# A change to a kernel

A Trainium2 kernel in Tile. Each change is traced through the code before it is run; then its result is given, and at the end why.

## The inputs

From the reference program:

~~~python
D_MODEL = 1024
BATCH = 1
SEQ = 1024
DEPTH = 1
DEC_BATCH = 1
DEC_SEQ = 256
PAST_LEN = 128
GRID_W = 64
GDN_HEADS = 4
GDN_DK = 128
GDN_DV = 128
CONV_K = 5
CHUNK = 64
ATT_HEADS = 4
ATT_KV_HEADS = 2
ATT_HD = 128
ATT_GROUP = ATT_HEADS // ATT_KV_HEADS
Q_BLOCK = 128
ROPE_THETA = 10000.0
D_FF = 4 * D_MODEL
EPS = 1e-6
GDN_QK = GDN_HEADS * GDN_DK
GDN_VW = GDN_HEADS * GDN_DV
GDN_CONV_W = 2 * GDN_QK + GDN_VW
ATT_Q = ATT_HEADS * ATT_HD
ATT_KV = ATT_KV_HEADS * ATT_HD
MIX_WIDTH = GDN_VW + ATT_Q
IN_SIZES = (GDN_CONV_W, GDN_VW, GDN_HEADS, GDN_HEADS, GDN_HEADS, GDN_HEADS, ATT_Q, ATT_KV, ATT_KV)
IN_WIDTH = sum(IN_SIZES)
kernel_name = "hybrid_bidir_gdn_axial_gqa_encoder"
_drawn_inputs = setup_inputs
def setup_inputs(seed: int = 0) -> dict:
    key = jax.random.key(seed)
    ks = jax.random.split(key, 20)
    f32 = jnp.float32
    def gain(k, shape):
        return 1.0 + 0.1 * jax.random.normal(k, shape, f32)
    dt = jnp.exp(jax.random.uniform(ks[6], (DEPTH, 2, GDN_HEADS), f32, math.log(0.001), math.log(0.1)))
    dt_bias = dt + jnp.log(-jnp.expm1(-dt))
    A_log = jnp.log(jax.random.uniform(ks[7], (DEPTH, 2, GDN_HEADS), f32, 1.0, 16.0))
    return {
        "x_prompt": jax.random.normal(ks[0], (BATCH, SEQ, D_MODEL), f32),
        "x_sample": jax.random.normal(ks[1], (DEC_BATCH, DEC_SEQ, D_MODEL), f32),
        "norm_mix_pre": gain(ks[2], (DEPTH, D_MODEL)),
        "w_in": jax.random.normal(ks[3], (DEPTH, D_MODEL, IN_WIDTH), f32) * D_MODEL ** -0.5,
        "conv_w": jax.random.normal(ks[4], (DEPTH, CONV_K, GDN_CONV_W), f32) * CONV_K ** -0.5,
        "A_log_f": A_log[:, 0],
        "A_log_b": A_log[:, 1],
        "dt_bias_f": dt_bias[:, 0],
        "dt_bias_b": dt_bias[:, 1],
        "gdn_norm_w": gain(ks[8], (DEPTH, GDN_DV)),
        "q_norm_w": gain(ks[9], (DEPTH, ATT_HD)),
        "k_norm_w": gain(ks[10], (DEPTH, ATT_HD)),
        "w_out": jax.random.normal(ks[11], (DEPTH, MIX_WIDTH, D_MODEL), f32) * MIX_WIDTH ** -0.5,
        "norm_mix_post": gain(ks[12], (DEPTH, D_MODEL)),
        "norm_mlp_pre": gain(ks[13], (DEPTH, D_MODEL)),
        "w_up": jax.random.normal(ks[14], (DEPTH, D_MODEL, D_FF), f32) * D_MODEL ** -0.5,
        "w_down": jax.random.normal(ks[15], (DEPTH, D_FF, D_MODEL), f32) * D_FF ** -0.5,
        "norm_mlp_post": gain(ks[16], (DEPTH, D_MODEL)),
    }
def setup_inputs(seed=0):
    import zlib
    import numpy as np
    out = dict(_drawn_inputs(seed))
    spreads = {}
    factors = {'q_norm_w': 3.855, 'k_norm_w': 3.766}
    for name, (base, spread) in spreads.items():
        noise = np.random.default_rng([zlib.crc32(name.encode()), seed]).standard_normal(out[name].shape)
        drawn = base * np.exp(spread * noise) if base else spread * noise
        out[name] = __import__('jax').numpy.asarray(drawn.astype(out[name].dtype))
    for name, factor in factors.items():
        out[name] = (out[name] * factor).astype(out[name].dtype)
    return out
~~~

## The kernel

This version passes the check below. Parts that the changes do not touch are left out, as marked.

~~~python
import math
from contextlib import ExitStack
import numpy as np
import concourse.bass as bass
import concourse.tile as tile
from concourse import mybir
F32 = mybir.dt.float32
F32R = mybir.dt.float32r
BF16 = mybir.dt.bfloat16
I32 = mybir.dt.int32
AF = mybir.ActivationFunctionType
ALU = mybir.AluOpType
AX = mybir.AxisListType
PSUM = bass.MemoryType.PSUM
DRAM = bass.MemoryType.DRAM
DM = 1024
NT = 10
TOK = 1280
NPR = 8
H = 4
KD = 8
FF = 4096
# ... lines 23 to 35 stand in the diff
    "a2 a2 a3 a3 a7 a7"
)
def consts():
    idx = np.arange(128)
    ident = np.eye(128, dtype=np.float32)
    lt = (idx[:, None] < idx[None, :]).astype(np.float32)
    le = (idx[:, None] <= idx[None, :]).astype(np.float32)
    cst = np.concatenate([ident, lt, lt.T, le, le.T], axis=1)
    t = np.arange(1024)
    inv = 10000.0 ** (-np.arange(32, dtype=np.float64) / 32)
    row = inv[:, None] * (t // 64)[None, :]
    col = inv[:, None] * (t % 64)[None, :]
    cos = np.concatenate([np.cos(row)] * 2 + [np.cos(col)] * 2)
    sin = np.concatenate([-np.sin(row), np.sin(row), -np.sin(col), np.sin(col)])
    rope = np.stack([cos, sin], axis=1).astype(np.float32)
    return np.ascontiguousarray(cst), np.ascontiguousarray(rope)
def build(ctx, tc, I, O):
    nc = tc.nc
    V, S, G, T, SP = nc.vector, nc.scalar, nc.gpsimd, nc.tensor, nc.sync
    def pool(name, bufs=1, side=None, space=None):
        kw = {}
        if side:
            kw["side"] = side
        if space is not None:
            kw["space"] = space
        return tc.tile_pool(name=name, bufs=bufs, **kw)
    def f32(ap):
        return ap.bitcast(F32)
    def split(hi, lo, src, heng=None, leng=None):
        (S.copy if heng is None else heng)(hi, src)
        (V if leng is None else leng).tensor_tensor(lo, src, f32(hi), ALU.subtract)
    def rsqrt(p, out, ss, n, inv_n, tag, x_out=None):
# ... lines 68 to 71 left out
        V.tensor_scalar(x, ss, inv_n, EPS, ALU.mult, ALU.add)
        V.tensor_scalar(xh, x, -0.5, None, ALU.mult)
        V.tensor_scalar(t.bitcast(I32), x.bitcast(I32), 1, None, ALU.logical_shift_right)
        V.tensor_scalar(y.bitcast(I32), t.bitcast(I32), -1.0, MAGIC, ALU.mult, ALU.add)
        for i in range(3):
# ... lines 77 to 81 left out
            V.scalar_tensor_tensor(out if i == 2 else y, t, 1.5, y, ALU.add, ALU.mult)
    const = ctx.enter_context(pool("const"))
    gcs = ExitStack()
    gc = gcs.enter_context(pool("gc", side="right"))
    ps = ctx.enter_context(pool("ps", space=PSUM))
    pst = ExitStack()
    ps2 = [pst.enter_context(pool("ps2", space=PSUM))]
    dr = ctx.enter_context(pool("dr", space=DRAM))
    eps = const.tile([128, 1], F32, name="eps")
    G.memset(eps, EPS)
    z_d = dr.tile([TOK, 512], F32, name="z_d")
    aqkv_d = [dr.tile([128, TOK], F32, name=f"aqkv{j}_d") for j in range(6)]
    arot_d = [dr.tile([128, TOK], F32, name=f"arot{j}_d") for j in range(8)]
    scale = 128.0 ** -0.5
    og_d = dr.tile([TOK, 512], F32, name="og_d")
    vis_d = [dr.tile([128, NT, 9, 128], F32, name=f"vis{h}_d") for h in range(H)]
    oT_d = dr.tile([128, NT, 4, 128], F32, name="oT_d")
    x1_d = dr.tile([TOK, DM], F32, name="x1_d")
    def mm_tile(name="mm"):
        return ps.tile([128, 512], F32, tag="mm", name=name, bufs=3)
    def b_tile(tag, bufs, own=None):
# ... lines 103 to 105 left out
    tr_tile = b_tile("tr", 2, ps)
    tq_tile = b_tile("tq", 1)
    iv_tile = b_tile("iv", 1)
    at_tile = b_tile("at", 1)
    ch_tile = b_tile("ch", 2)
    po_tile = b_tile("po", 1)
    pd_tile = b_tile("pd", 3)
    def x_rows(t):
        return I["x_prompt"][t * 128:(t + 1) * 128] if t < NPR else I["x_sample"][(t - NPR) * 128:(t - NPR + 1) * 128]
    def y_rows(t):
        return O["y_prompt"][t * 128:(t + 1) * 128] if t < NPR else O["y_sample"][(t - NPR) * 128:(t - NPR + 1) * 128]
    tstack = ExitStack()
    tp_ = tstack.enter_context(pool("tp"))
    hstack = ExitStack()
    hp = hstack.enter_context(pool("hp"))
    h_hi = hp.tile([128, KD, TOK], F32R, name="h_hi")
    h_lo = hp.tile([128, KD, TOK], F32R, name="h_lo")
    gates = gc.tile([128, NT, 16], F32, name="gates")
    nstack = ExitStack()
    xp = nstack.enter_context(pool("xp", side="right"))
    xstack = ExitStack()
    xs = xstack.enter_context(pool("xs", side="right"))
    def x_load(t):
        x = xs.tile([128, DM], F32, tag="x", name="x", bufs=3)
        SP.dma_start(out=x, in_=x_rows(t))
        return x
    x = x_load(0)
    ident = const.tile([128, 128], F32, name="ident")
    SP.dma_start(out=ident, in_=I["c_cst"][:, 0:128])
    wpre = xs.tile([128, DM], F32, name="wpre")
    SP.dma_start(out=wpre, in_=I["norm_mix_pre"].partition_broadcast(128))
    def to_T(p, xn, d_hi, d_lo, t):
        for g in range(2):
            tp = tr_tile("xt")
            for k in range(4):
                T.transpose(tp[:, k * 128:(k + 1) * 128], xn[:, (g * 4 + k) * 128:(g * 4 + k + 1) * 128], ident)
            src = tp.rearrange("p (k c) -> p k c", k=4)
            hi = d_hi[:, g * 4:g * 4 + 4, t * 128:(t + 1) * 128]
            lo = d_lo[:, g * 4:g * 4 + 4, t * 128:(t + 1) * 128]
            split(hi, lo, src)
    def x_proc(t, x):
        junk = xs.tile([128, DM], F32, tag="junk", name="junk", bufs=1)
        ss = xs.tile([128, 1], F32, tag="ss", name="ss", bufs=3)
        S.activation(junk, x, AF.Square, accum_out=ss)
        rs = xs.tile([128, 1], F32, tag="rs", name="rs", bufs=3)
        rsqrt(xs, rs, ss, 1, 1.0 / DM, "n0")
        xn = xs.tile([128, DM], F32, tag="xn", name="xn", bufs=2)
        V.scalar_tensor_tensor(xn, x, rs, wpre, ALU.mult, ALU.mult)
        to_T(xs, xn, h_hi, h_lo, t)
    w_in = I["w_in"]
    def load_block(segs):
        wts = []
        for k in range(KD):
            raw = xp.tile([128, 512], F32, tag="wraw", name="wraw", bufs=4)
            o = 0
            for c0, n in segs:
                SP.dma_start(out=raw[:, o:o + n], in_=w_in[k * 128:(k + 1) * 128, c0:c0 + n])
                o += n
            whi = xp.tile([128, 512], F32R, tag="whi", name="whi", bufs=8)
            wlo = xp.tile([128, 512], F32R, tag="wlo", name="wlo", bufs=8)
            split(whi, wlo, raw, leng=G)
            wts.append((whi, wlo))
        return wts
    def nat_mm(t, wts):
        tk = slice(t * 128, (t + 1) * 128)
        pm = mm_tile("pn")
        for k in range(KD):
            whi, wlo = wts[k]
            T.matmul(pm, lhsT=h_hi[:, k, tk], rhs=whi, start=(k == 0), stop=False)
            T.matmul(pm, lhsT=h_hi[:, k, tk], rhs=wlo, start=False, stop=False)
            T.matmul(pm, lhsT=h_lo[:, k, tk], rhs=whi, start=False, stop=(k == KD - 1))
        return pm
    def nat_z(t, wts):
        tk = slice(t * 128, (t + 1) * 128)
        pm = nat_mm(t, wts)
        th = xp.tile([128, 512], F32, tag="th", name="th", bufs=2)
        S.activation(th, pm, AF.Tanh, scale=0.5)
        zs = xp.tile([128, 4, 128], F32, tag="zs", name="zs", bufs=2)
        V.scalar_tensor_tensor(zs.rearrange("p a b -> p (a b)"), th, 1.0, pm, ALU.add, ALU.mult)
        G.tensor_tensor(zs, zs, gw[:, None, :].to_broadcast([128, 4, 128]), ALU.mult)
        SP.dma_start(out=z_d[tk], in_=zs.rearrange("p a b -> p (a b)"))
# ... lines 187 to 189 left out
    SP.dma_start(out=gw, in_=I["gdn_norm_w"].partition_broadcast(128))
    G.tensor_scalar(gw, gw, 0.5, None, ALU.mult)
# ... lines 192 to 196 left out
    SP.dma_start(out=incl, in_=I["c_cst"][:, 384:640].rearrange("p (a b) -> p a b", a=2))
    m_le, m_ge = incl[:, 0], incl[:, 1]
    strict = gc.tile([128, 2, 128], F32R, name="strict")
    G.dma_start(out=strict, in_=I["c_cst"][:, 128:384].rearrange("p (a b) -> p a b", a=2))
# ... lines 201 to 203 left out
    V.tensor_copy(identr, ident)
# ... lines 205 to 207 left out
    G.memset(ones1, 1.0)
# ... lines 209 to 213 left out
    SP.dma_start(out=rows, in_=I["conv_w"].rearrange("k (c p) -> (k c) p", p=128))
    nrow = xp.tile([2, 2, 128], F32, name="nrow")
    for i, nm in enumerate(("q_norm_w", "k_norm_w")):
        SP.dma_start(out=nrow[i:i + 1, 0], in_=I[nm][None, :])
# ... lines 218 to 220 left out
    pw = tr_tile("pw")
    T.transpose(pw[:, 0:60], rows, ident[0:60, 0:60])
    for i in range(2):
        T.transpose(pw[:, 64 + 2 * i:66 + 2 * i], nrow[:, i], ident[0:2, 0:2])
# ... lines 225 to 227 left out
    gw_raw = xp.tile([128, KD, 16], F32, name="gw_raw")
    SP.dma_start(out=gw_raw, in_=w_in[:, 2048:2064].rearrange("(k p) c -> p k c", p=128))
    gw2 = xp.tile([128, KD, 32], F32R, name="gw2")
    split(gw2[:, :, 0:16], gw2[:, :, 16:32], gw_raw)
    for t0, n in ((0, 512), (512, 512), (1024, 256)):
        pg = mm_tile("pg")
        for k in range(KD):
            T.matmul(pg[0:32, :n], lhsT=gw2[:, k], rhs=h_hi[:, k, t0:t0 + n], start=(k == 0), stop=False)
        for k in range(KD):
            T.matmul(pg[0:16, :n], lhsT=gw2[:, k, 0:16], rhs=h_lo[:, k, t0:t0 + n], start=False, stop=(k == KD - 1))
        gT = xp.tile([32, 512], F32, tag="gT", name="gT", bufs=2)
        V.tensor_copy(gT[:, :n], pg[0:32, :n])
        pt = tr_tile("gtr")
        for j in range(n // 128):
            T.transpose(pt[:, j * 32:(j + 1) * 32], gT[:, j * 128:(j + 1) * 128], ident[0:32, 0:32])
# ... lines 243 to 245 left out
        S.copy(tmp[:, :m], pv[:, :, 0:16])
        V.tensor_tensor(gates[:, t0 // 128:t0 // 128 + m], tmp[:, :m], pv[:, :, 16:32], ALU.add)
    xstack.close()
    nstack.close()
    gst = ExitStack()
    gts = ExitStack()
    gt = gts.enter_context(pool("gt", side="right"))
    ab = gt.tile([128, 2, 8], F32, name="ab")
    for i, nm in enumerate(("A_log_f", "A_log_b", "dt_bias_f", "dt_bias_b")):
        SP.dma_start(out=ab[:, i // 2, (i % 2) * 4:(i % 2) * 4 + 4], in_=I[nm].partition_broadcast(128))
    na = gt.tile([128, 8], F32, name="na")
    S.activation(na, ab[:, 0], AF.Exp)
# ... lines 258 to 264 left out
    S.activation(u0, u0, AF.Exp)
    V.tensor_scalar(u0, u0, 1.0, None, ALU.add)
    V.reciprocal(beta, u0)
    V.tensor_tensor(u0, gates[:, :, 8:16], ab[:, 1][:, None, :].to_broadcast([128, NT, 8]), ALU.add)
# ... lines 269 to 303 left out
    def proj_T(c, dst, segs):
        wts = []
        for g in range(2):
            raw = tp_.tile([128, 4, 128], F32, tag="wraw", name="wraw", bufs=2)
            SP.dma_start(out=raw, in_=w_in[g * 512:(g + 1) * 512, c:c + 128].rearrange("(k p) c -> p k c", p=128))
            whi = tp_.tile([128, 4, 128], F32R, tag="whi", name="whi", bufs=3)
            wlo = tp_.tile([128, 4, 128], F32R, tag="wlo", name="wlo", bufs=3)
            split(whi, wlo, raw)
            wts.append((whi, wlo))
        for t0, n, c0 in segs:
            pm = mm_tile("pt")
            for k in range(KD):
                whi, wlo = (w[:, k % 4] for w in wts[k // 4])
# ... lines 317 to 320 left out
    def sum_sq(p, tp, n, ss):
        for j in range(n):
            junk = p.tile([128, 128], BF16, tag="gj", name="gj", bufs=1)
            S.activation(junk, tp[:, j * 128:(j + 1) * 128], AF.Square, accum_out=ss[:, j:j + 1])
    att = {}
    def att_proj(j):
# ... lines 327 to 332 left out
        raw = tp_.tile([128, TOK], F32, tag="cp", name="araw", bufs=2)
# ... lines 334 to 340 left out
        for t0 in range(0, NT, 4):
            n = min(4, NT - t0)
            tp = at_tile("at")
# ... lines 344 to 347 left out
            else:
                cs = slice(t0 * 128, (t0 + n) * 128)
# ... lines 350 to 354 left out
        rs = rsa[:, j]
        rsqrt(gp, rs, ssa[:, j], NT, 1.0 / 128, "na")
        w = nw[:, j // 4]
        for c0, n in ((0, 1024), (1024, 256)):
            cs = slice(c0, c0 + n)
# ... lines 360 to 362 left out
        if j >= 4:
            for t0 in range(0, NT, 4):
# ... lines 365 to 369 left out
                cs = slice(t0 * 128, (t0 + n) * 128)
# ... lines 371 to 374 left out
        SP.dma_start(out=arot_d[j], in_=raw)
    def conv_proj(ct, dst):
        cp = tp_.tile([128, 1286], F32, tag="cp", name="cp", bufs=2)
        for c0 in (0, 1026, 1284):
# ... lines 379 to 390 left out
    def gdn_qk(h):
# ... lines 392 to 395 left out
        for t0 in range(0, NT, 4):
            n = min(4, NT - t0)
            tp = tq_tile("kt")
# ... lines 399 to 409 left out
        for t0 in range(0, NT, 4):
            n = min(4, NT - t0)
            tp = tq_tile("qt")
# ... lines 413 to 432 left out
    def gdn_v(h):
# ... lines 434 to 436 left out
        for t0 in range(0, NT, 4):
            n = min(4, NT - t0)
            tp = tq_tile("vt")
# ... lines 440 to 448 left out
        for t0, n in ((0, 2), (2, 2), (4, 2), (6, 2), (8, 2)):
# ... lines 450 to 473 left out
    def gdn_sub(h):
# ... lines 475 to 482 left out
        SP.dma_start(out=c_d[:, 0], in_=Ct)
        SP.dma_start(out=c_d[:, 1], in_=Cc[:, 1])
# ... lines 485 to 488 left out
        for p in range(31, 0, -1):
            n = 32 - p
            prod = gp.tile([80, 256], F32, tag="prod", name="prod", bufs=2)
# ... lines 492 to 497 left out
    def gdn_lev(h):
        C, Rm = Cs[h], Rms[h]
        r_d = dr.tile([80, 32, 32], F32, tag="r_d", name="r_d", bufs=2)
        SP.dma_start(out=r_d, in_=Rm)
# ... lines 502 to 520 left out
        py = iv_tile("py")[:, 0:320].rearrange("p (t c) -> p t c", t=NT)
# ... lines 522 to 541 left out
        for t0 in (0, 5):
# ... lines 543 to 548 left out
        for t0 in (0, 5):
# ... lines 550 to 556 left out
        SP.dma_start(out=vis_d[h][:, :, 1], in_=C[:, :, 1])
        SP.dma_start(out=vis_d[h][:, :, 8], in_=C[:, :, 0])
# ... lines 559 to 569 left out
    def vis_load(h, i, ts):
        both = []
        for d in range(2):
            vis = gp.tile([128, 6, 128], F32, tag="vis", name="vis", bufs=10)
            src = vis_d[h][:, ts[d], 3 - 3 * d:9 - 3 * d]
# ... lines 575 to 579 left out
    nstack = ExitStack()
# ... lines 581 to 583 left out
        SP.dma_start(out=x, in_=arot_d[j][:, c0:c0 + n])
        split(hi, lo, x, leng=leng)
    def load_k(kv):
        hi = ap.tile([128, TOK], F32R, tag="k_hi", name="k_hi", bufs=2)
        lo = ap.tile([128, TOK], F32R, tag="k_lo", name="k_lo", bufs=2)
        for c0, n in ((0, 512), (512, 512), (1024, 256)):
            load_rot(4 + kv, c0, n, hi[:, c0:c0 + n], lo[:, c0:c0 + n], V)
        return hi, lo
    def load_v(kv):
        hi = ap.tile([128, NT, 128], F32R, tag="v_hi", name="v_hi", bufs=2)
        lo = ap.tile([128, NT, 128], F32R, tag="v_lo", name="v_lo", bufs=2)
        fl = lambda a: a.rearrange("p t c -> p (t c)")
        for c0, n in ((0, 512), (512, 512), (1024, 256)):
# ... lines 597 to 599 left out
        return ps.tile([128, 512], F32, tag="mm", name="ps_s", bufs=3)
    def p_slots():
        while True:
            for tag, n in (("wraw", 2), ("whi", 3), ("wlo", 3)):
                for _ in range(n):
                    yield tp_.tile([128, 512], F32, tag=tag, name="P", bufs=n)
            for _ in range(NPB):
                yield ap.tile([128, 512], F32, tag="P", name="P", bufs=NPB)
            for tag, n in (("cp", 2), ("cy", 1)):
                for _ in range(n):
                    x = tp_.tile([128, 2, 512], F32, tag=tag, name="P", bufs=n)
                    yield x[:, 0]
                    yield x[:, 1]
    P_slots = p_slots()
    def att_S(k, qc, j, t0, n, q0, q):
# ... lines 615 to 618 left out
        tk = slice((q - q0) * 128, (q - q0 + 1) * 128)
# ... lines 620 to 622 left out
        for i, c0 in enumerate(range(0, nk, kw)):
            pm = s_tile()
            ck = slice(t0 * 128 + c0, t0 * 128 + c0 + kw)
            T.matmul(pm[:, :kw], lhsT=q_hi[:, tk], rhs=k_hi[:, ck], start=True, stop=False)
            T.matmul(pm[:, :kw], lhsT=q_hi[:, tk], rhs=k_lo[:, ck], start=False, stop=False)
            T.matmul(pm[:, :kw], lhsT=q_lo[:, tk], rhs=k_hi[:, ck], start=False, stop=True)
            V.tensor_reduce(mx[:, i:i + 1], pm[:, :kw], AX.X, ALU.max)
            halves.append(pm)
        nh = len(halves)
        V.scalar_tensor_tensor(mx[:, 0:1], mx[:, 0:1], mx[:, nh - 1:nh], nsa[:, j, q:q + 1], ALU.max, ALU.mult)
        Pt = [next(P_slots) for _ in halves]
        for i, pm in enumerate(halves):
            S.activation(Pt[i][:, :kw], pm[:, :kw], AF.Exp, bias=mx[:, 0:1], scale=rsa[:, j, q:q + 1],
                         accum_out=sm[:, i:i + 1])
        if nh == 2:
            V.tensor_tensor(sm[:, 0:1], sm[:, 0:1], sm[:, 1:2], ALU.add)
        V.reciprocal(sm[:, 0:1], sm[:, 0:1])
        for x in Pt:
            G.tensor_tensor(x[:, :kw], x[:, :kw], sm[:, 0:1].to_broadcast([128, kw]), ALU.mult)
        return Pt
    def att_PV(v, t0, n, c, Ps, po):
        v_hi, v_lo = v
        w = len(Ps) * 128
        tp = tr_tile("ptr")
        for i, Pt in enumerate(Ps):
            T.transpose(tp[:, i * 128:(i + 1) * 128], Pt[c // 4][:, c % 4 * 128:c % 4 * 128 + 128], ident)
        p_hi = ap.tile([128, 512], F32R, tag="p_hi", name="p_hi", bufs=3)
        p_lo = ap.tile([128, 512], F32R, tag="p_lo", name="p_lo", bufs=3)
        split(p_hi[:, :w], p_lo[:, :w], tp[:, :w])
# ... lines 652 to 657 left out
    def load_q(i):
        kv, g, t0, n, q0 = groups[i]
        w = min(4, n) * 128
        hi = ap.tile([128, 512], F32R, tag="q_hi", name="q_hi", bufs=3)
        lo = ap.tile([128, 512], F32R, tag="q_lo", name="q_lo", bufs=3)
        load_rot(2 * kv + g, q0 * 128, w, hi[:, :w], lo[:, :w], G)
        qcs[i] = (hi, lo)
    def all_S():
        for i, (kv, g, t0, n, q0) in enumerate(groups):
            pend[i] = []
            for q in range(q0, q0 + min(4, n)):
                pend[i].append(att_S(ks[kv], qcs[i], 2 * kv + g, t0, n, q0, q))
                yield
    stream = all_S()
    def open_S(i):
        return sum(len(x) for j, p in pend.items() if j >= i for x in p)
    def need_S(i):
        while i < NGR and len(pend.get(i, ())) < min(4, groups[i][3]):
            next(stream)
# ... lines 677 to 681 left out
    pst = ExitStack()
    ps2[0] = pst.enter_context(pool("ps3", space=PSUM))
# ... lines 684 to 686 left out
    def step(h, q, i, ts, n):
        last = i == n - 1
        vs = []
        for d, vis in enumerate(ahead.pop((h, q, i), None) or vis_load(h, i, ts)):
            qT, kT, vn = (vis[:, 3 * d + a] for a in range(3))
            A, Y, kn = (vis[:, a] for a in ((4, 5, 3), (0, 1, 2))[d])
            vs.append((qT, kT, kn, vn, A, Y))
        rs = [v[3] for v in vs]
        o1 = None
        St = state.get((h, q))
        if i:
# ... lines 698 to 703 left out
            for d in range(2):
                hd = 4 * d + h
                r = gp.tile([128, 128], F32, tag="r", name="r", bufs=4)
                V.scalar_tensor_tensor(r, p1[:, d], negc[:, ts[d], hd:hd + 1], vs[d][3], ALU.mult, ALU.add)
                S.activation(o1[:, d], p1[:, 2 + d], AF.Copy, scale=cum[:, 0, ts[d], hd:hd + 1])
                rs[d] = r
        p2 = ch_tile("p2").rearrange("p (a b) -> p a b", a=4)
        for d in range(2):
            T.matmul(p2[:, d], lhsT=vs[d][5], rhs=rs[d], start=True, stop=True)
        vt = gp.tile([128, 2, 128], F32, tag="vt", name="vt", bufs=3)
        for d in range(2):
            S.activation(vt[:, d], p2[:, d], AF.Copy, scale=sca[:, h, ts[d], d:d + 1])
        p3 = ch_tile("p3").rearrange("p (a b) -> p a b", a=4)
        if not last:
# ... lines 718 to 722 left out
            else:
                for d in range(2):
                    V.scalar_tensor_tensor(Sn[:, d], St[:, d], cum[:, 2, ts[d], 4 * d + h:4 * d + h + 1], p3[:, d], ALU.mult, ALU.add)
# ... lines 726 to 728 left out
        for d in range(2):
            t = ts[d]
            o = oa[:, t, h]
            if (t, h) not in seen:
                seen[t, h] = 1
                if o1 is None:
                    S.copy(o, p3[:, 2 + d])
                else:
                    V.tensor_tensor(o, o1[:, d], p3[:, 2 + d], ALU.add)
            else:
                V.tensor_tensor(o, o, p3[:, 2 + d], ALU.add)
                if o1 is not None:
                    G.tensor_tensor(o, o, o1[:, d], ALU.add)
                seen[t, h] = 2
    def finish(ts):
        zt = gp.tile([128, 2, H, 128], F32, tag="zt", name="zt", bufs=2)
        so = gp.tile([128, 2, H], F32, tag="so", name="so", bufs=2)
        for i, t in enumerate(ts):
            SP.dma_start(out=zt[:, i], in_=z_d[t * 128:(t + 1) * 128].rearrange("p (h c) -> p h c", h=H))
            for h in range(H):
                junk = gp.tile([128, 128], BF16, tag="gj", name="gj", bufs=1)
                S.activation(junk, oa[:, t, h], AF.Square, scale=rqa[:, h, t:t + 1], accum_out=so[:, i, h:h + 1])
# ... lines 751 to 753 left out
        for i, t in enumerate(ts):
# ... lines 755 to 758 left out
    for i in range(NPR):
        for q, (t0, n) in enumerate(SEQS):
            if i < n:
                ts = (t0 + i, t0 + n - 1 - i)
                for h in range(H):
                    step(h, q, i, ts, n)
                if seen[ts[0], 0] == 2:
                    finish(ts)
    gst.close()
    gcs.close()
    wst = ExitStack()
    wo = wst.enter_context(pool("wo", side="right"))
    wts = []
    wraw = [wo.tile([128, DM], F32, tag="wo_lo", name=f"wo_raw{k}", bufs=KD + 1) for k in range(KD)]
    for k in range(KD):
        SP.dma_start(out=wraw[k], in_=I["w_out"][k * 128:(k + 1) * 128])
    def convert_w():
        for k in range(KD):
            whi = wo.tile([128, DM], F32R, name=f"wo_hi{k}")
            wlo = wo.tile([128, DM], F32R, tag="wo_lo", name=f"wo_lo{k}", bufs=KD + 1)
            split(whi, wlo, wraw[k])
            wts.append((whi, wlo))
            yield
    wcv = convert_w()
    def out_prep(t):
        tk = slice(t * 128, (t + 1) * 128)
# ... lines 785 to 787 left out
        SP.dma_start(out=og, in_=og_d[tk])
        tp = ch_tile("otr")
        for a in range(4):
            T.transpose(tp[:, a * 128:(a + 1) * 128], og[:, a * 128:(a + 1) * 128], ident)
        split(o_hi[:, 0:4], o_lo[:, 0:4], tp.rearrange("p (a c) -> p a c", a=4))
        oa_t = wo.tile([128, 4, 128], F32, tag="oat", name="oa_t", bufs=1)
        SP.dma_start(out=oa_t, in_=oT_d[:, t])
        split(o_hi[:, 4:8], o_lo[:, 4:8], oa_t)
        return o_hi, o_lo
    wpo = wo.tile([128, DM], F32, name="wpo")
    SP.dma_start(out=wpo, in_=I["norm_mix_post"].partition_broadcast(128))
    def out_mm(t, o_hi, o_lo, p):
        ss = p.tile([128, 3], F32, tag="ss", name="ss", bufs=2)
        mix = p.tile([128, DM], F32, tag="mix", name="mix", bufs=1 if p is wo else 2)
        for cb in range(2):
            cs = slice(cb * 512, cb * 512 + 512)
            pm = mm_tile("pmx")
            for k in range(KD):
                whi, wlo = wts[k]
                T.matmul(pm, lhsT=o_hi[:, k], rhs=whi[:, cs], start=(k == 0), stop=False)
                T.matmul(pm, lhsT=o_hi[:, k], rhs=wlo[:, cs], start=False, stop=False)
                T.matmul(pm, lhsT=o_lo[:, k], rhs=whi[:, cs], start=False, stop=(k == KD - 1))
            S.activation(mix[:, cs], pm, AF.Square, accum_out=ss[:, cb:cb + 1])
            V.tensor_tensor(mix[:, cs], wpo[:, cs], pm, ALU.mult)
        return ss, mix
    ops = []
    for i, (kv, g, t0, n, q0) in enumerate(groups):
        if i == 2:
            ks[1] = load_k(1)
            vs_[1] = load_v(1)
        if i + 2 < NGR:
            load_q(i + 2)
        need_S(i)
        po = po_tile("po")
        nq = min(4, n)
        if i == NGR - 1:
            ops.append(out_prep(0))
        for c in range(n):
            if (c % 2 == 0 or n < 4) and open_S(i) < LA:
                next(stream, None)
            att_PV(vs_[kv], t0, n, c, pend[i], po)
            if i >= WI:
                next(wcv, None)
        need_S(i + 1)
        w = nq * 128
        ot = ap.tile([128, 512], F32, tag="ot", name="ot", bufs=2)
        S.copy(ot[:, :w], po[:, :w])
        SP.dma_start(out=oT_d[:, q0:q0 + nq, kv * 2 + g], in_=ot[:, :w].rearrange("p (t c) -> p t c", t=nq))
    for _ in wcv:
        pass
# ... lines 838 to 854 stand in the diff
        V.tensor_scalar(r[:, 1:2], ss, -0.5 / DM, -0.5 * EPS, ALU.mult, ALU.add)
        V.reciprocal(r[:, 0:1], r[:, 0:1])
        V.scalar_tensor_tensor(r[:, 2:3], r[:, 0:1], r[:, 1:2], r[:, 0:1], ALU.mult, ALU.mult)
        V.scalar_tensor_tensor(r[:, 3:4], r[:, 2:3], 1.5, r[:, 0:1], ALU.add, ALU.mult)
        return r[:, 3:4]
    def x_tile(t):
# ... lines 861 to 874 stand in the diff
            ops.append(out_prep(t + 1))
# ... lines 876 to 1068 stand in the diff
]
_OUTS = {"y_prompt": (1024, DM), "y_sample": (256, DM)}
def kernel(**inputs):
    import concourse.bacc as bacc
    from concourse.bass_utils import run_bass_kernel_spmd
    nc = bacc.Bacc("TRN2", target_bir_lowering=False, num_devices=1)
    arrays, I, O = {}, {}, {}
    cst, rope = consts()
    host = {k: np.ascontiguousarray(inputs[k][0]) for k in _INS}
    host["c_cst"], host["c_rope"] = cst, rope
    for name, a in host.items():
        arrays[f"in_{name}"] = a
        I[name] = nc.dram_tensor(f"in_{name}", a.shape, F32, kind="ExternalInput").ap()
    for name, shape in _OUTS.items():
        O[name] = nc.dram_tensor(f"out_{name}", shape, F32, kind="ExternalOutput").ap()
    with tile.TileContext(nc) as tc, ExitStack() as ctx:
        build(ctx, tc, I, O)
    r = run_bass_kernel_spmd(nc, [arrays], core_ids=[0])
    got = r.results[0]
    return got["out_y_prompt"].reshape(1, 1024, DM), got["out_y_sample"].reshape(1, 256, DM)
~~~

## The check

Each version is built for the chip and then run in the instruction-level simulator with its race detector on. The run must end, and the outputs must be finite and agree with the reference within bounds. A version can fail by a data race, a semaphore race, a deadlock, NaN or inf, wrong values, a read of memory that it has not written, or a refusal by the build. The simulator fills memory that was never written with NaN and refuses most reads of bytes that still belong to an earlier tile. Tile gives a tile its slot at its first write; tiles of one tag take their slots in the order in which the code first writes them, while other ready work may be reordered; a deadlock over slots is found when the kernel is built.

## Change 1, to the kernel above

~~~diff
--- before.py
+++ after.py
@@ -23,13 +23,11 @@
 EPS = 1e-6
 MAGIC = float(0x5F3759DF)
 SEQS = ((0, 8), (8, 2))
-UPC = (2, 4)
-XA = 3
+QS = (1, 3, 4, 3, 3, 2)
 LA = 15
 VP = 2
 NPB = 2
 WI = 11
-UT = 8
 ORDER = (
     "K0 K0 K0 K0 E0 E0 E0 E0 K1 E0 K1 S0 K1 K1 L0 E1 E1 V0 V0 E1 E1 L0 E1 K2 K2 K2 K2 E2 E2 E2 V1 E2 E2 "
     "V1 S1 K3 S2 K3 K3 L1 L1 V2 K3 L2 V2 V3 V3 E3 L2 a0 a0 E3 E3 a4 E3 E3 a4 S3 L3 a5 L3 a5 a6 a6 a1 a1 "
@@ -838,17 +836,19 @@
     cur = out_mm(0, *ops[0], wo)
     nstack.close()
     tstack.close()
-    mp = ctx.enter_context(pool("mp"))
-    m_hi = mp.tile([128, KD, TOK], F32R, name="m_hi")
-    m_lo = mp.tile([128, KD, TOK], F32R, name="m_lo")
+    HT = NT // 2
+    HW = HT * 128
+    NP = FF // 256
+    SW = HW // 2
+    us = ExitStack()
+    mp = us.enter_context(pool("mp"))
+    def m_tile(j, name="mc", dt=F32):
+        return mp.tile([128, 4, SW], dt, tag=f"mc{j}", name=name, bufs=1)
+    mc = [[m_tile(2 * j + i) for i in range(2)] for j in range(7)]
     nstack = ExitStack()
     pp = nstack.enter_context(pool("pp"))
     wpm = pp.tile([128, DM], F32, name="wpm")
     SP.dma_start(out=wpm, in_=I["norm_mlp_pre"].partition_broadcast(128))
-    def load_up(f, k, n, raw, whi, wlo):
-        src = I["w_up"][k * 128:(k + n) * 128, f * 128:(f + 1) * 128]
-        SP.dma_start(out=raw, in_=src.rearrange("(k p) c -> p k c", p=128))
-        split(whi[:, k:k + n], wlo[:, k:k + n], raw)
     def rsqrt_dm(p, ss):
         r = p.tile([128, 4], F32, tag="rsq", name="rsq", bufs=2)
         S.activation(r[:, 0:1], ss, AF.Sqrt, scale=1.0 / DM, bias=eps)
@@ -861,14 +861,36 @@
         x = pp.tile([128, DM], F32, tag="x", name="x", bufs=2)
         SP.dma_start(out=x, in_=x_rows(t))
         return x
-    def out_post(t, x, ss, mix):
+    def out_norm(t, x, ss, mix):
         tk = slice(t * 128, (t + 1) * 128)
         V.tensor_tensor(ss[:, 0:1], ss[:, 0:1], ss[:, 1:2], ALU.add)
         V.scalar_tensor_tensor(x, mix, rsqrt_dm(pp, ss[:, 0:1]), x, ALU.mult, ALU.add)
         SP.dma_start(out=x1_d[tk], in_=x)
         S.activation(mix, x, AF.Square, accum_out=ss[:, 2:3])
         V.scalar_tensor_tensor(mix, x, rsqrt_dm(pp, ss[:, 2:3]), wpm, ALU.mult, ALU.mult)
-        to_T(pp, mix, m_hi, m_lo, t)
+    def to_M(xn, t):
+        c0 = t % HT * 128
+        g = []
+        for i in range(2):
+            tp = tr_tile("xt")
+            for k in range(4):
+                T.transpose(tp[:, k * 128:(k + 1) * 128], xn[:, (i * 4 + k) * 128:(i * 4 + k + 1) * 128], ident)
+            g.append(tp.rearrange("p (k c) -> p k c", k=4))
+        for i in range(2):
+            lo, n = max(c0, i * SW), min(c0 + 128, i * SW + SW) - max(c0, i * SW)
+            if n <= 0:
+                continue
+            b11, b21, b22, t4, t1, t2, t3 = (m[i][:, :, lo - i * SW:lo - i * SW + n] for m in mc)
+            g0, g1 = (x[:, :, lo - c0:lo - c0 + n] for x in g)
+            if t < HT:
+                S.copy(b11, g0)
+                S.copy(b21, g1)
+            else:
+                S.copy(b22, g1)
+                V.tensor_tensor(t1, g0, b11, ALU.subtract)
+                V.tensor_tensor(t3, b22, g0, ALU.subtract)
+                G.tensor_tensor(t2, b22, t1, ALU.subtract)
+                G.tensor_tensor(t4, t2, b21, ALU.subtract)
     prev = None
     for t in range(NT):
         if t + 1 < NT:
@@ -876,193 +898,272 @@
         x = x_tile(t)
         if t:
             cur = out_mm(t, *ops[t], pp)
-        if t == UT:
-            up0 = [pp.tile([128, KD, 128], F32R, name=f"up0_{i}") for i in range(2)]
-            raw = pp.tile([128, KD, 128], F32, tag="x", name="up0_raw", bufs=2)
-            load_up(0, 0, KD, raw, *up0)
         if t == NT - 1:
             wst.close()
-            mr = ctx.enter_context(pool("mr", side="right"))
+            mr = us.enter_context(pool("mr", side="right"))
+            uw = us.enter_context(pool("uw", side="right"))
         if prev is not None:
-            out_post(t - 1, *prev)
+            out_norm(t - 1, *prev)
+            to_M(prev[2], t - 1)
         prev = (x, *cur)
-    out_post(NT - 1, *prev)
-    nstack.close()
     pst.close()
     ps2[0] = ctx.enter_context(pool("ps4", space=PSUM))
-    mp = ctx.enter_context(pool("mp2"))
-    acc = mp.tile([128, NT, DM], F32, name="acc")
-    NP = FF // 256
-    HT = NT // 2
     nprod = [0]
     def p_tile():
         nprod[0] += 1
-        return (pd_tile if nprod[0] % 5 < 3 else tr_tile)("pd")
-    def up_w(f):
-        if f == 0:
-            return up0
-        whi = mr.tile([128, KD, 128], F32R, tag="up_hi", name="up_hi", bufs=2)
-        wlo = mr.tile([128, KD, 128], F32R, tag="up_lo", name="up_lo", bufs=2)
-        for k in (0, KD // 2):
-            raw = mr.tile([128, KD // 2, 128], F32, tag="up_raw", name="up_raw", bufs=2)
-            load_up(f, k, KD // 2, raw, whi, wlo)
-        return whi, wlo
-    def up(f):
-        whi, wlo = up_w(f)
-        r = mr.tile([128, TOK], F32, tag="r", name="r", bufs=4)
-        rt[f] = r
-        for t0, n in ((0, 512), (512, 512), (1024, 256)):
-            ts = slice(t0, t0 + n)
-            pm = mm_tile("pu")
-            for k in range(KD):
-                T.matmul(pm[:, :n], lhsT=whi[:, k], rhs=m_hi[:, k, ts], start=(k == 0), stop=False)
-                T.matmul(pm[:, :n], lhsT=whi[:, k], rhs=m_lo[:, k, ts], start=False, stop=False)
-                T.matmul(pm[:, :n], lhsT=wlo[:, k], rhs=m_hi[:, k, ts], start=False, stop=(k == KD - 1))
-            S.activation(r[:, ts], pm[:, :n], AF.Relu)
-            G.tensor_tensor(r[:, ts], r[:, ts], r[:, ts], ALU.mult)
-            yield
-    dn_slots = list(range(8))
-    def dn_tile(i, name, dt=F32):
-        return mp.tile([128, 512], dt, tag=f"dn{dn_slots[i]}", name=name, bufs=1)
-    def dn_hi():
-        return [mp.tile([128, 512], F32R, tag=f"dn_hi{i}", name=f"dn_hi{i}", bufs=1) for i in range(7)]
-    def fo_tiles():
-        hi = mp.tile([128, 7, 128], F32R, tag="fo_hi", name="fo_hi", bufs=2)
-        lo = mp.tile([128, 7, 128], F32R, tag="fo_lo", name="fo_lo", bufs=2)
+        return (pd_tile, pd_tile, pd_tile, mm_tile, mm_tile, mm_tile, tr_tile, tr_tile)[(nprod[0] - 1) % 8]("pd")
+    r_d = [dr.tile([128, NP, HW], F32, name=f"r{j}_d") for j in range(7)]
+    mh, ml = {}, {}
+    mspare = [14]
+    def prep_m(j):
+        for i in range(2):
+            mh[j, i] = mr.tile([128, 4, SW], F32R, name=f"mh{j}_{i}")
+            ml[j, i] = m_tile(mspare[0], "ml", F32R)
+            split(mh[j, i], ml[j, i], mc[j][i])
+            mspare[0] = 2 * j + i
+    UP = ((0, 0), (1, 1), (4, 5), (5, 6), (3, 4), (6, 2), (2, 3))
+    raws, ua = {}, {}
+    def up_raw(p):
+        raws[p] = uw.tile([128, KD, 256], F32, tag="uraw", name="uraw", bufs=2)
+        SP.dma_start(out=raws[p], in_=I["w_up"][:, p * 256:(p + 1) * 256].rearrange("(k p) c -> p k c", p=128))
+    def up_w(p, i):
+        a = UP[i][0]
+        if i == 0:
+            raw = raws.pop(p)
+            a11, a12, a21, a22 = (raw[:, k:k + 4, f:f + 128] for f in (0, 128) for k in (0, 4))
+            s = [uw.tile([128, 4, 128], F32, tag=f"us{x}", name="us", bufs=1) for x in range(4)]
+            ua[p] = [a11, a12, a22, *s]
+            G.tensor_tensor(s[0], a21, a22, ALU.add)
+            G.tensor_tensor(s[1], s[0], a11, ALU.subtract)
+            G.tensor_tensor(s[2], a11, a21, ALU.subtract)
+            G.tensor_tensor(s[3], a12, s[1], ALU.subtract)
+        hi = uw.tile([128, 4, 128], F32R, tag="uhi", name="uhi", bufs=3)
+        lo = uw.tile([128, 4, 128], F32R, tag="ulo", name="ulo", bufs=3)
+        split(hi, lo, ua[p][a])
         return hi, lo
-    def down_w(p):
-        w = I["w_down"]
-        f0 = p * 256
-        b12, b11, b21, b22 = raws = [dn_tile(i, "dn_raw") for i in range(4)]
-        for x, (r0, c0) in zip(raws, ((0, 512), (0, 0), (128, 0), (128, 512))):
-            SP.dma_start(out=x, in_=w[f0 + r0:f0 + r0 + 128, c0:c0 + 512])
-        hi = dn_hi()
-        lo = [None] * 7
-        def sp(j, x, slot, eng=V):
-            lo[j] = dn_tile(slot, "dn_lo", F32R)
-            split(hi[j], lo[j], x, leng=eng)
-        t3 = dn_tile(4, "t3")
-        V.tensor_tensor(t3, b22, b12, ALU.subtract)
-        V.tensor_tensor(b12, b12, b11, ALU.subtract)
-        t1 = b12
-        t2 = dn_tile(6, "t2")
-        V.tensor_tensor(t2, b22, t1, ALU.subtract)
-        sp(0, b11, 5)
-        sp(2, b22, 1)
-        sp(5, t3, 3)
-        sp(1, b21, 4)
-        V.tensor_tensor(b21, b21, t2, ALU.subtract)
-        sp(4, t2, 7)
-        sp(3, t1, 6)
-        sp(6, b21, 0)
-        dn_slots[0], dn_slots[2] = dn_slots[2], dn_slots[0]
-        return hi, lo
-    def down_f(p, c):
-        hi, lo = fo_tiles()
-        v = mp.tile([128, 4, 128], F32, tag="fo_s", name="fo_s", bufs=1)
-        t1, t2 = (slice((c + i * HT) * 128, (c + i * HT) * 128 + 128) for i in range(2))
-        ra, rb = rt[2 * p], rt[2 * p + 1]
-        a11, a12, a21, a22 = ra[:, t1], rb[:, t1], ra[:, t2], rb[:, t2]
-        G.tensor_tensor(v[:, 0], a21, a22, ALU.add)
-        G.tensor_tensor(v[:, 2], a11, a21, ALU.subtract)
-        G.tensor_tensor(v[:, 1], v[:, 0], a11, ALU.subtract)
-        G.tensor_tensor(v[:, 3], a12, v[:, 1], ALU.subtract)
-        for i, a in enumerate((a11, a12, a22)):
-            split(hi[:, i], lo[:, i], a, leng=G)
-        split(hi[:, 3:7], lo[:, 3:7], v, leng=G)
-        return hi, lo
-    def prod(pm, fo, i, dw, j, first=True, last=True):
-        T.matmul(pm, lhsT=fo[0][:, i], rhs=dw[0][j], start=first, stop=False)
-        T.matmul(pm, lhsT=fo[0][:, i], rhs=dw[1][j], start=False, stop=False)
-        T.matmul(pm, lhsT=fo[1][:, i], rhs=dw[0][j], start=False, stop=last)
+    def up_mm(w, b):
+        pms = []
+        for i in range(2):
+            pm = p_tile()[:, :SW]
+            for k in range(4):
+                T.matmul(pm, lhsT=w[0][:, k], rhs=mh[b, i][:, k], start=(k == 0), stop=False)
+                T.matmul(pm, lhsT=w[1][:, k], rhs=mh[b, i][:, k], start=False, stop=False)
+                T.matmul(pm, lhsT=w[0][:, k], rhs=ml[b, i][:, k], start=False, stop=(k == 3))
+            pms.append((slice(i * SW, i * SW + SW), pm))
+        return pms
+    rt = {}
+    def u_tile(tag, bufs=1):
+        return ur.tile([128, HW], F32, tag=tag, name=tag, bufs=bufs)
+    def relu2(x):
+        S.activation(x, x, AF.Relu)
+        S.activation(x, x, AF.Square)
+    def up_post(p, i, pms):
+        if i == 0:
+            rt["u"] = u_tile("u", 2)
+        if i in (1, 3, 4):
+            rt[i] = u_tile(f"u{i}")
+        for cs, pm in pms:
+            if i == 0:
+                S.copy(rt["u"][:, cs], pm)
+            elif i == 1:
+                V.tensor_tensor(rt[1][:, cs], rt["u"][:, cs], pm, ALU.add)
+            elif i in (2, 5):
+                V.tensor_tensor(rt["u"][:, cs], rt["u"][:, cs], pm, ALU.add)
+            elif i == 3:
+                V.tensor_tensor(rt[3][:, cs], rt["u"][:, cs], pm, ALU.add)
+            elif i == 4:
+                V.tensor_tensor(rt[4][:, cs], rt[3][:, cs], pm, ALU.add)
+                V.tensor_tensor(rt["u"][:, cs], rt["u"][:, cs], pm, ALU.add)
+            else:
+                V.tensor_tensor(rt[3][:, cs], rt[3][:, cs], pm, ALU.subtract)
+        def out(j, x):
+            SP.dma_start(out=r_d[j][:, p], in_=x)
+        if i == 1:
+            relu2(rt[1])
+            out(0, rt[1])
+        elif i == 4:
+            relu2(rt[4])
+            out(2, rt[4])
+        elif i == 5:
+            relu2(rt["u"])
+            for x in range(3):
+                rt["s", x] = u_tile(f"s{x}")
+            a11, a21, a22 = rt[1], rt["u"], rt[4]
+            G.tensor_tensor(rt["s", 0], a21, a22, ALU.add)
+            G.tensor_tensor(rt["s", 1], rt["s", 0], a11, ALU.subtract)
+            G.tensor_tensor(rt["s", 2], a11, a21, ALU.subtract)
+            for x in range(3):
+                out(3 + x, rt["s", x])
+        elif i == 6:
+            relu2(rt[3])
+            rt["s", 3] = u_tile("s3")
+            G.tensor_tensor(rt["s", 3], rt[3], rt["s", 1], ALU.subtract)
+            out(1, rt[3])
+            out(6, rt["s", 3])
+    DN = ((0, 0, ((0, 0, 1), (1, 1, 1))), (5, 5, ((1, 1, 1), (0, 1, -1))), (3, 3, ((1, 1, 1), (1, 0, 1))),
+          (6, 2, ((0, 1, 1),)), (4, 4, ((1, 1, 1),)), (1, 1, ((0, 0, 1),)), (2, 6, ((1, 0, -1),)))
+    P0 = [sum(QS[:n]) for n in range(len(QS))]
+    LAST = len(QS) - 1
+    dslots = list(range(8))
+    db = {}
+    DNAME = ("b11", "b21", "b22", "t1", "t2", "t3", "t4")
+    def d_tile(j, shape, name="dw", dt=F32):
+        return dp.tile([128, *shape], dt, tag=f"dw{j}", name=name, bufs=1)
+    def down_load(n, i):
+        q = QS[n]
+        if i == 0:
+            db[n] = {}
+        b = db[n]
+        x = d_tile(dslots[i], (q, 512))
+        b[("t1", "b11", "b22", "b21", "t3", "t2", "t4")[i]] = x, dslots[i]
+        f = lambda name: b[name][0]
+        if i < 4:
+            h, d = ((0, 512), (0, 0), (1, 512), (1, 0))[i]
+            w = I["w_down"][P0[n] * 256:(P0[n] + q) * 256].rearrange("(p h r) d -> h r p d", h=2, r=128)
+            SP.dma_start(out=x, in_=w[h, :, :, d:d + 512])
+        elif i == 4:
+            G.tensor_tensor(x, f("b22"), f("t1"), ALU.subtract)
+            G.tensor_tensor(f("t1"), f("t1"), f("b11"), ALU.subtract)
+        elif i == 5:
+            G.tensor_tensor(x, f("b22"), f("t1"), ALU.subtract)
+        else:
+            G.tensor_tensor(x, f("b21"), f("t2"), ALU.subtract)
+            spare = dslots[7]
+            dslots[:] = [spare] + [b[DNAME[j]][1] for _, j, _ in DN]
+    def spare_tile(n, j, shape):
+        x = d_tile(db[n]["spare"], shape, "dl", F32R)
+        raw, db[n]["spare"] = db[n][DNAME[j]]
+        return x, raw
+    fr, fo, dw = {}, {}, {}
+    def pos(s):
+        return s // 7, s % 7
+    NS = 7 * LAST
+    def down_r(s):
+        n, i = pos(s)
+        fr[s] = dp.tile([128, QS[n], HW], F32, tag="fr", name="fr", bufs=2)
+        SP.dma_start(out=fr[s], in_=r_d[DN[i][0]][:, P0[n]:P0[n] + QS[n]])
+    def r_tile(tag, shape):
+        return dp.tile([128, *shape], F32R, tag=tag, name=tag, bufs=2)
+    def w_tile(shape):
+        return dp.tile([128, *shape], F32R, tag="dhi", name="dhi", bufs=3)
+    def down_prep(s):
+        n, i = pos(s)
+        q = QS[n]
+        hi, lo = r_tile("fhi", (q, HW)), r_tile("flo", (q, HW))
+        split(hi, lo, fr.pop(s))
+        fo[s] = hi, lo
+        if i == 0:
+            db[n]["spare"] = dslots[0]
+        lo, raw = spare_tile(n, DN[i][1], (q, 512))
+        hi = w_tile((q, 512))
+        split(hi, lo, raw, leng=G)
+        dw[s] = hi, lo
     def half(t, d):
         return acc[:, t, d * 512:(d + 1) * 512]
-    PRODS = (((0, 0), ((0, 0, 1), (1, 1, 1))), ((6, 2), ((0, 1, 1),)), ((5, 5), ((1, 1, 1), (0, 1, -1))),
-             ((1, 1), ((0, 0, 1),)), ((4, 4), ((1, 1, 1),)), ((3, 3), ((1, 1, 1), (1, 0, 1))), ((2, 6), ((1, 0, -1),)))
     seen_acc = set()
-    def down(c, fo, dw):
-        for (i, j), targets in PRODS:
-            pm = p_tile()
-            prod(pm, fo, i, dw, j)
-            for tt, d, sign in targets:
-                t = c + tt * HT
-                if (t, d) in seen_acc:
-                    V.tensor_tensor(half(t, d), half(t, d), pm, ALU.add if sign > 0 else ALU.subtract)
-                else:
-                    V.tensor_copy(half(t, d), pm)
-                    seen_acc.add((t, d))
-    rt = {}
-    for f in range(3):
-        if f == 2:
-            dw = down_w(0)
-        for _ in up(f):
-            pass
-    fo = down_f(0, 0)
-    for p in range(NP - 1):
-        nxt = up(2 * p + 3)
+    def prod(q, r, w, c, targets):
+        pm = p_tile()
+        tk = slice(c * 128, c * 128 + 128)
+        for k in range(q):
+            T.matmul(pm, lhsT=r[0][:, k, tk], rhs=w[0][:, k], start=(k == 0), stop=False)
+            T.matmul(pm, lhsT=r[0][:, k, tk], rhs=w[1][:, k], start=False, stop=False)
+            T.matmul(pm, lhsT=r[1][:, k, tk], rhs=w[0][:, k], start=False, stop=(k == q - 1))
+        for tt, d, sign in targets:
+            t = c + tt * HT
+            if (t, d) in seen_acc:
+                V.tensor_tensor(half(t, d), half(t, d), pm, ALU.add if sign > 0 else ALU.subtract)
+            elif sign > 0:
+                V.tensor_copy(half(t, d), pm)
+                seen_acc.add((t, d))
+            else:
+                V.tensor_scalar(half(t, d), pm, -1.0, None, ALU.mult)
+                seen_acc.add((t, d))
+    up_raw(0)
+    out_norm(NT - 1, *prev)
+    seq = [(p, i) for p in range(NP) for i in range(7)]
+    ws = {}
+    early = []
+    for i in range(2):
+        prep_m(i)
+        early.append(up_mm(up_w(0, i), UP[i][1]))
+    to_M(prev[2], NT - 1)
+    nstack.close()
+    ur = us.enter_context(pool("ur"))
+    up_raw(1)
+    for i in range(2):
+        up_post(0, i, early[i])
+    for s in (2, 3):
+        prep_m(UP[s][1])
+        ws[seq[s]] = up_w(*seq[s])
+    for s, (p, i) in enumerate(seq):
+        if s < 2:
+            continue
+        if s + 2 < len(seq):
+            if s + 2 < 7:
+                prep_m(UP[s + 2][1])
+            ws[seq[s + 2]] = up_w(*seq[s + 2])
+        up_post(p, i, up_mm(ws.pop((p, i)), UP[i][1]))
+        if i == 6 and p + 2 < NP:
+            up_raw(p + 2)
+    us.close()
+    dp = ctx.enter_context(pool("dp"))
+    acc = dp.tile([128, NT, DM], F32, name="acc")
+    for i in range(7):
+        if i == 4:
+            down_r(0)
+        down_load(0, i)
+    down_r(1)
+    down_prep(0)
+    lops = {}
+    q = QS[LAST]
+    def last_ops(j, tags):
+        r, w, _ = DN[j]
+        x = dp.tile([128, q, HW], F32, tag="fr", name="fr", bufs=2)
+        SP.dma_start(out=x, in_=r_d[r][:, P0[LAST]:P0[LAST] + q])
+        y = w_tile((2, q, HW)) if tags == "dhi" else r_tile(tags, (2, q, HW))
+        split(y[:, 0], y[:, 1], x)
+        if j == 0:
+            db[LAST]["spare"] = dslots[0]
+        z, raw = spare_tile(LAST, w, (2, q, 512))
+        split(z[:, 0], z[:, 1], raw, leng=G)
+        lops[j] = (y[:, 0], y[:, 1]), (z[:, 0], z[:, 1])
+    for s in range(NS):
+        n, i = pos(s)
+        if s + 1 < NS:
+            down_prep(s + 1)
         for c in range(HT):
-            cur, fo = fo, (down_f(p, c + 1) if c + 1 < HT else None)
-            down(c, cur, dw)
-            if c in UPC:
-                next(nxt, None)
-        for _ in nxt:
-            pass
-        if p + 2 < NP:
-            dw = down_w(p + 1)
-            fo = down_f(p + 1, 0)
-            for _ in up(2 * p + 4):
-                pass
-    for t in range(HT):
-        V.tensor_tensor(half(t, 1), half(t, 1), half(t + HT, 1), ALU.add)
-        G.tensor_tensor(half(t + HT, 0), half(t + HT, 1), half(t + HT, 0), ALU.subtract)
-    wpf = mr.tile([128, KD, 128], F32, tag="up_lo", name="wpf", bufs=2).rearrange("p a b -> p (a b)")
+            prod(QS[n], fo[s], dw[s], c, DN[i][2])
+        if s + 2 < NS:
+            down_r(s + 2)
+        down_load(n + 1, i)
+    for j, tags in enumerate(("dhi", "fhi", "flo", "dhi", "fhi", "flo", "dhi")):
+        last_ops(j, tags)
+    wpf = dp.tile([128, DM], F32, name="wpf")
     SP.dma_start(out=wpf, in_=I["norm_mlp_post"].partition_broadcast(128))
-    hi = dn_hi()
-    lo = [None] * 4
-    for i in range(2):
-        f0 = (NP - 1) * 256 + i * 128
-        for d in range(2):
-            j = 2 * i + d
-            x = dn_tile(j, "dn_raw")
-            SP.dma_start(out=x, in_=I["w_down"][f0:f0 + 128, d * 512:d * 512 + 512])
-            lo[j] = dn_tile(4 + j, "dn_lo", F32R)
-            split(hi[j], lo[j], x)
-    dw = (hi, lo)
-    def last_f(t):
-        hi, lo = fo_tiles()
-        for i in range(2):
-            split(hi[:, i], lo[:, i], rt[2 * NP - 2 + i][:, t * 128:(t + 1) * 128], leng=G)
-        return hi, lo
-    def x1_tile(t):
-        if t % 2:
-            x1 = mr.tile([128, KD, 128], F32, tag="up_hi", name="x1", bufs=2).rearrange("p a b -> p (a b)")
-        else:
-            x1 = mr.tile([128, TOK], F32, tag="r", name="x1", bufs=4)[:, :DM]
-        SP.dma_start(out=x1, in_=x1_d[t * 128:(t + 1) * 128])
-        return x1
-    fo = last_f(0)
-    x1s = {t: x1_tile(t) for t in range(XA)}
-    for t in range(NT):
-        for d in range(2):
-            pm = p_tile()
-            prod(pm, fo, 0, dw, d, last=False)
-            prod(pm, fo, 1, dw, 2 + d, first=False)
-            V.tensor_tensor(half(t, d), half(t, d), pm, ALU.add)
-        if t + 1 < NT:
-            fo = last_f(t + 1)
-        if t + XA < NT:
-            x1s[t + XA] = x1_tile(t + XA)
-        x1 = x1s[t]
-        junk = mr.tile([128, DM], BF16, tag="up_raw", name="junk", bufs=2)
-        ss = mp.tile([128, 1], F32, tag="ss", name="ss", bufs=2)
-        S.activation(junk, acc[:, t], AF.Square, accum_out=ss)
-        rs = rsqrt_dm(mp, ss)
-        last = t == NT - 1
-        (V if last else G).tensor_tensor(acc[:, t], acc[:, t], wpf, ALU.mult)
-        for c0, n in ((0, 512), (512, 512)) if last else ((0, DM),):
-            cs = slice(c0, c0 + n)
-            V.scalar_tensor_tensor(acc[:, t, cs], acc[:, t, cs], rs, x1[:, cs], ALU.mult, ALU.add)
-            SP.dma_start(out=y_rows(t)[:, cs], in_=acc[:, t, cs])
+    def x1_tiles(c):
+        x = dp.tile([128, 2, DM], F32, tag="fr", name="x1", bufs=2)
+        SP.dma_start(out=x, in_=x1_d.rearrange("(h c p) d -> c p h d", h=2, p=128)[c])
+        return x
+    x1s = {c: x1_tiles(c) for c in range(2)}
+    for c in range(HT):
+        if c + 1 in range(2, HT):
+            x1s[c + 1] = x1_tiles(c + 1)
+        for j in range(7):
+            prod(q, *lops[j], c, DN[j][2])
+        V.tensor_tensor(half(c, 1), half(c, 1), half(c + HT, 1), ALU.add)
+        V.tensor_tensor(half(c + HT, 0), half(c + HT, 1), half(c + HT, 0), ALU.subtract)
+        for t in (c, c + HT):
+            x1 = x1s[c][:, t // HT]
+            junk = dp.tile([128, DM], BF16, tag="junk", name="junk", bufs=1)
+            ss = dp.tile([128, 1], F32, tag="ss", name="ss", bufs=2)
+            S.activation(junk, acc[:, t], AF.Square, accum_out=ss)
+            rs = rsqrt_dm(dp, ss)
+            last = c == HT - 1
+            (V if last else G).tensor_tensor(acc[:, t], acc[:, t], wpf, ALU.mult)
+            for c0, n in ((0, 512), (512, 512)) if last else ((0, DM),):
+                cs = slice(c0, c0 + n)
+                V.scalar_tensor_tensor(acc[:, t, cs], acc[:, t, cs], rs, x1[:, cs], ALU.mult, ALU.add)
+                SP.dma_start(out=y_rows(t)[:, cs], in_=acc[:, t, cs])
 _INS = [
     "x_prompt", "x_sample", "norm_mix_pre", "w_in", "conv_w", "A_log_f", "A_log_b", "dt_bias_f", "dt_bias_b",
     "gdn_norm_w", "q_norm_w", "k_norm_w", "w_out", "norm_mix_post", "norm_mlp_pre", "w_up", "w_down", "norm_mlp_post",
~~~

### Trace

1. Hunks in order.
 - Constants: `UPC`, `XA`, `UT` go; `QS = (1, 3, 4, 3, 3, 2)` arrives.
 - `m_hi`/`m_lo` become `mc` tiles (tags `mc0`..`mc14`, [128,4,320]) in pool `mp` on stack `us`.
 - `out_post` splits into `out_norm` and `to_M` (tag `tr`, PSUM).
 - `up0` goes; pools `mr` and `uw` open on the right.
 - The up projection becomes a seven-product scheme: `prep_m`, `up_w`, `up_mm`, `up_post`, with results in DRAM `r_d`.
 - The down projection becomes chunked: `dslots`, `down_load`, `down_r`, `down_prep`, `prod`, with tags `dw0`..`dw7`, `fr`, `fhi`, `flo`, `dhi`.
 - The last chunk uses `last_ops`; `x1` uses tag `fr`.

2. `to_M` slices. For t=0, c0=0: i=0 gives lo=0, n=128; i=1 gives n=128-320<0 and is skipped. For t=2, c0=256: i=0 gives 64 columns and i=1 gives lo=320, n=64. For t=9, c0=512: only i=1, offset 192, n=128. All 320 columns of each tile are covered. `V.tensor_tensor(t1, g0, b11, ...)` has one PSUM input, and both G lines take only SBUF operands. Two `tr` buffers hold the two `g` tiles. Legal.

3. Algebra of up. `t1=b12-b11`, `t3=b22-b12`, `t2=b22-t1`, `t4=t2-b21`; S1=a21+a22, S2=S1-a11, S3=a11-a21, S4=a12-S2. `UP` pairs a11·b11, a12·b21, S2·t2, S3·t3, S1·t1, S4·b22, a22·t4. `up_post` forms C11=M1+M2, U2, U3=U2+S3t3, C22=U3+S1t1, C12=U2+S1t1+S4b22, C21=U3-a22t4. These are the right sums.

4. `prep_m` spare tags. `mspare` starts at 14: j=0,i=0 puts `ml` in mc14 and frees mc0; j=0,i=1 uses mc0 and frees mc1; j=1 uses mc1, then mc2. Are b11 and b21 split away before `to_M(prev[2], NT-1)` reads them? That call, for t=9, touches the i=1 slices of b11 (mc1) and b21 (mc3) after `prep_m(0)` and `prep_m(1)`. `prep_m(1)` starts with mspare=1, so `ml[1,0]` goes to mc1, which b11's second half holds until t=9's subtraction reads it. `ml[1,0]` is then delayed until the t=9 read, and `up_mm` of step (0,1) with it. Could this close a cycle? The t=9 transposes need `tr` tiles. `early` holds 2+2 `p_tile` results unread until `ur` opens: tags pd, pd, pd, mm, none of them `tr`. The t=9 inputs come from `out_norm`, which does not need the early products. `ml[1,1]` goes to mc2, b21's first half, released by `split(mh[1,0], ml[1,0], mc[1][0])`. No cycle is visible, provided queues follow readiness, since the t=9 work is ready without them.

5. SBUF during up. `mp` 15×5,120=76,800; `mr` 14×5,120=71,680; `uw` 16,384+8,192+12,288=36,864; `ur` 9×2,560=23,040. The sum is 208,384 against about 208 KiB, leaving about 4,400 for `const`; printed there are `ident` (512) and `eps`. Other `const` tiles, if any, stand in lines left out, so the total cannot be completed. For `dp`: acc 40,960, dw at most 8×8,192=65,536, fr 20,480, fhi and flo 40,960, dhi 3×10,240=30,720, wpf 4,096, junk 2,048: at most 204,800 plus small tiles. That fits.

6. Down algebra. `down_load` gives t4=b21-t2 (opposite sign to up). `DN` has (2,6) with sign -1 into half(1,0), and the end takes C22 minus it: U3 + a22(b21-t2), correct. (5,5) now writes half(0,1) first, with sign -1, which `V.tensor_scalar(half(t, d), pm, -1.0, ...)` handles.

7. Slot rotation, chunk 0. `down_load(0, 0..6)` uses dslots 0..6: t1 in 0, b11 in 1, b22 in 2, b21 in 3, t3 in 4, t2 in 5, t4 in 6. At i=6, `dslots[:] = [spare] + [...]` gives [7,1,4,0,2,5,3,6]. `down_prep(0)` comes after it, so `db[n]["spare"] = dslots[0]` is 7, a tag never used. lo0 goes to 7 and raw b11 (1) becomes spare; lo1 goes to 1, lo2 to 4, lo3 to 0, and lo6 to 3. Thus lo_i stands in dslots[i], and `down_load(1, i)` reuses dslots[i] after product i. Sound for chunk 0.

8. Is the spare also right for chunk 1? Order in trip s=6: `down_prep(s + 1)` runs first, then the products, then `down_load(n + 1, i)`, i.e. `down_load(1, 6)`. So `down_prep(7)`, with n=1 and i=0, executes `db[n]["spare"] = dslots[0]` before `down_load(1, 6)` rotates the list. dslots is still [7,1,4,0,2,5,3,6], so the spare is 7. The free tag would be dslots[7]=6. What stands in dw7? Trip s=0 ran `down_load(1, 0)` with `d_tile(dslots[0], ...)`: chunk 1's t1 tile. That tile is live until position 2 of chunk 1, since `DN[2]` has weight index 3, t1, read in `down_prep(9)`.

9. Following that. Call the lo tiles L7, L8, L9.
 - L7 has tag dw7, `bufs=1`, and must wait for t1's release.
 - `split(hi, lo, raw, leng=G)` at s=7 reads b11 (tag 1) while writing L7.
 - L8 takes tag 1, so it waits for b11's last reader, the write of L7.
 - L9 takes the tag of t3 (4), so it waits for t3's last reader, the write of L8.
 - t1's last reader is the split at s=9, `V/G` form `tensor_tensor(lo, src, f32(hi), ALU.subtract)`, which writes L9.
 
 Hence L7 waits on t1's release, which waits on L9, which waits on L8, which waits on L7. No reordering breaks this, because every edge is a slot or a data dependence.

10. Does anything close it, such as t1 having another copy? t1 has one tile, entered in `b` as `x, dslots[i]`, and `spare_tile` reads `db[n][DNAME[j]]`, the same tile. Chunk 1 is reached, since NS=35. The tag has one buffer. Nothing printed closes the cycle. The last chunk alone is safe: `last_ops(0, ...)` runs after `down_load(5, 6)`.

11. Remaining places. `last_ops` uses dhi three times (j=0,3,6) with 3 buffers, and fhi and flo twice each with 2: enough. The `w_down` view `(p h r)` matches r_d's partition and chunk order. `x1_tiles` pairs t=c with t=c+5, as `x1s[c][:, t // HT]` reads.

12. Weighing. The slot cycle at `down_prep(7)` is certain on every schedule and appears when the scheduler allocates slots at build. The unfinished space total for up is only possible as a fault. The forecast is a deadlock over the `dw` slots.

Verdict before the run: it deadlocks (chance of passing: 4 in 100).

### Result

The version deadlocked.

~~~text
DeadlockException: Deadlock detected!
Tile dl_14812 (needed by I-14815, InstTensorTensor from kernel.py::64) is waiting for a slot of tag 'dw7' of pool 'dp' (bufs=1); all of that tag's slots are held by dw_14610.
Tile dl_14849 (needed by I-14852, InstTensorTensor from kernel.py::64) is waiting for a slot of tag 'dw1' of pool 'dp' (bufs=1); all of that tag's slots are held by dw_14652.
Tile dw_15415 (needed by I-15416, InstDMACopy from kernel.py::1023) is waiting for a slot of tag 'dw3' of pool 'dp' (bufs=1); all of that tag's slots are held by dw_14843.
Tile dhi_14994 (needed by I-14995, InstTensorCopy from kernel.py::63) is waiting for a slot of tag 'dhi' (without tag= or offset=, a tile's tag is its name) of pool 'dp' (bufs=3); all of that tag's slots are held by dhi_14813, dhi_14850, dhi_14922.
Tile dl_14921 (needed by I-14924, InstTensorTensor from kernel.py::64) is waiting for a slot of tag 'dw2' of pool 'dp' (bufs=1); all of that tag's slots are held by dw_14768.
Tile pd_14961 (needed by I-14962, InstMatmult from kernel.py::1068) is waiting for a slot of tag 'mm' of pool 'ps' (bufs=3); all of that tag's slots are held by pd_14853, pd_14865, pd_14877.
Tile fhi_14917 (needed by I-14919, InstTensorCopy from kernel.py::63) is waiting for a slot of tag 'fhi' (without tag= or offset=, a tile's tag is its name) of pool 'dp' (bufs=2); all of that tag's slots are held by fhi_14808, fhi_14845.
Tile fr_15057 (needed by I-15058, InstDMACopy from kernel.py::1044) is waiting for a slot of tag 'fr' (without tag= or offset=, a tile's tag is its name) of pool 'dp' (bufs=2); all of that tag's slots are held by fr_14913, fr_14985.
If the tiles on a line above must be live at the same time, raise bufs= for their tag or give some of them another tag.
  line 1185, in kernel: with tile.TileContext(nc) as tc, ExitStack() as ctx:
~~~

## Trying a fix

Steps 8 and 9 found it: `dl_14812` wants `dw7`, held by `dw_14610` (t1); `dl_14849` wants `dw1`, held by `dw_14652` (b11); `dl_14921` wants `dw2`, t3's tag here, not 4. Before rotation the spare is `dslots[7]`; only chunk 0 prepares after rotation.

~~~diff
--- before.py
+++ after.py
@@ -1054,5 +1054,5 @@
         fo[s] = hi, lo
         if i == 0:
-            db[n]["spare"] = dslots[0]
+            db[n]["spare"] = dslots[7 if n else 0]
         lo, raw = spare_tile(n, DN[i][1], (q, 512))
         hi = w_tile((q, 512))
~~~

For chunk 1 the first lo tile takes tag 6, freed by chunk 0's t4 split. Each later one takes the raw tag just freed, so the rotated list again names the lo tiles in product order, for every chunk. `last_ops` runs after the last rotation and keeps `dslots[0]`. No tile is added. The remaining risk is a fault after chunk 1 that the deadlock hid, such as in the last chunk or in rounding; the algebra and buffer counts there agree. Chance of passing: 86 in 100.

The patched version passed the check.

The run confirms that the waits over the tags now resolve through all chunks and that the tiles fit; the patched version was not run on a chip. The patch cures the fault and gives up no part of the change. The try's "only chunk 0 prepares after rotation" holds for `down_prep` alone: `last_ops(0, ...)` also follows the rotation, so its `dslots[0]` is right. The code shows no other place to mend.

## Why change 1 failed

The deciding rule comes from the code: an index into a rotating list means a free tag only in the list state it was written for. `dslots[0]` is the spare after `down_load(n, 6)` rotates the list, `dslots[7]` before it, and with `bufs=1` a tag whose tile is still live is a wait, here one that closes the ring of step 9. Before the change, `down_w` placed every raw and lo tile of a block in one call and swapped two entries of `dn_slots` at its end, so no index was read across a boundary.

On a chip. The build stops while the instructions are being ordered, so no program exists and nothing reaches a chip.

The trace in hindsight. Steps 8 and 9 decided it, by running the call order of trip s=6 with real tag numbers; the cause is the real one.

Step 9 has a false number: "L9 takes the tag of t3 (4)". In chunk 1, `down_load(1, 4)` puts t3 in `dslots[4]`, which is 2; tag 4 holds b22. The ring is unaffected, since L9 still waits on t3's reader. Step 10's "The last chunk alone is safe" holds only among the chunks after the first, since step 7 rightly finds chunk 0 sound too.

Step 5's byte sums recount correctly, but the `const` total rested on left-out lines. The patched version changes no tile shape or buffer count, and it builds, so the space doubt is settled. Step 4's open question about a cycle around `ml[1, 0]` and the t=9 transposes is settled the same way.

To carry over. When one step of a loop rotates a list of single-buffer tags and another step picks a free tag from it by index, run the call order at the chunk boundary and check that the spare index is read against the list state it assumes, before or after the rotation, in a middle chunk as well as the first and last.
